# A change to a kernel

A Trainium2 kernel in Tile. Each change is traced through the code before it is run; then its result is given, and at the end why.

## The inputs

From the reference program:

~~~python
D_MODEL = 1024
BATCH = 1
SEQ = 512
DEPTH = 2
GRID_W = 64
CTX_LEN = 256
EPS = 1e-6
N_BRANCH = 4
BRANCH_W = D_MODEL // 2
CHUNK = GRID_W
CONV_W = 4
CONV_LEFT = 2
RG_W = BRANCH_W
RG_BLOCKS = 8
RG_BW = RG_W // RG_BLOCKS
RG_C = 8.0
GLA_H = 4
GLA_DK = BRANCH_W // (2 * GLA_H)
GLA_DV = BRANCH_W // GLA_H
GLA_RANK = 16
GLA_GATE_NORM = 16.0
HG_H = 4
HG_DK = 128
HG_DV = BRANCH_W // HG_H
ML_H = 4
ML_DK = BRANCH_W // ML_H
ML_DV = BRANCH_W // ML_H
N_GROUPS = 4
EXPERTS_PER_GROUP = 4
N_EXPERTS = N_GROUPS * EXPERTS_PER_GROUP
TOP_K = 2
D_EXPERT = D_MODEL // 2
MOE_BLOCK = 128
IN_WIDTH = sum(w for _, w in IN_PARTS)
kernel_name = 'hybrid_bidir_recurrent_hmoe_dit'
~~~

The reference program's inputs, by name, type and shape:

~~~text
x: float32 [1, 512, 1024]
c: float32 [1, 1024]
ctx: float32 [1, 256, 1024]
c_ctx: float32 [1024]
ada_w: float32 [2, 1024, 6144]
ada_b: float32 [2, 6144]
norm_mix_g: float32 [2, 1024]
norm_ffn_g: float32 [2, 1024]
w_in: float32 [2, 1024, 7216]
rg_conv_w: float32 [2, 4, 512]
rg_conv_b: float32 [2, 512]
rg_gate_w: float32 [2, 2, 2, 8, 64, 64]
rg_gate_b: float32 [2, 2, 2, 512]
rg_lambda: float32 [2, 2, 512]
gla_w_lr: float32 [2, 2, 16, 256]
gla_b_lr: float32 [2, 2, 256]
gla_norm_g: float32 [2, 128]
hgrn_lb_logits: float32 [2, 2, 512]
hgrn_norm_g: float32 [2, 128]
ml_conv_w: float32 [2, 4, 1024]
ml_conv_b: float32 [2, 1024]
ml_gate_b: float32 [2, 2, 2, 4]
ml_norm_g: float32 [2, 128]
w_branch: float32 [2, 4, 512, 1024]
w_merge: float32 [2, 1024, 4096]
b_merge: float32 [2, 4096]
w_out: float32 [2, 1024, 1024]
moe_w_group: float32 [2, 1024, 4]
moe_b_group: float32 [2, 4]
moe_w_expert: float32 [2, 1024, 16]
moe_b_expert: float32 [2, 16]
moe_w1: float32 [2, 16, 1024, 512]
moe_w3: float32 [2, 16, 1024, 512]
moe_w2: float32 [2, 16, 512, 1024]
final_norm_g: float32 [1024]
~~~

## The kernel

This version passes the check below. Parts that the changes do not touch are left out, as marked.

~~~python
from contextlib import ExitStack, nullcontext
import concourse.bass as bass
import concourse.tile as tile
from concourse import mybir
F32 = mybir.dt.float32
R32 = mybir.dt.float32r
BF16 = mybir.dt.bfloat16
I32 = mybir.dt.int32
AF = mybir.ActivationFunctionType
A = mybir.AluOpType
AX = mybir.AxisListType
PSUM = bass.MemoryType.PSUM
DRAM = bass.MemoryType.DRAM
ET = mybir.EngineType
D = 1024
KD = 8
NCTX = 256
NLAT = 512
TOK = NCTX + NLAT
NCH = TOK // 128
# ... lines 21 to 36 left out
PIN = (14, 0)
SLOTS = ((9, 10, 11, 0, 1, 2, 3, 4, 5, 6, 7, 8), (9, 10, 11, 6, 7, 8, 0, 1, 2, 3, 4, 5))
DPOS = 6
LA = (2, 1)
NF, NG = 1, 0
FZ = ((0, 0, 0, 0), (0, 0, 0, 0))
NA0, NA1 = 12 - NF - sum(FZ[0]), 8 - NG - sum(FZ[1])
# ... lines 44 to 50 stand in the diff
INFO = mybir.DependencyInfo(mybir.DependencyClass.Sync, mybir.DependencyReason.DATA)
YP = 5
HP = 0
XP = 4
MS = ('PE',)
# ... lines 56 to 73 left out
    def tile(self, shape, dt=F32, name="", tag=None, bufs=1):
        n = 1
        for d in shape[1:]:
            n *= d
        w = n if dt != BF16 else (n + 1) // 2
        if self.off + w > TW:
            self.cur, self.off = self.k.t(), 0
        v = self.cur[: shape[0], self.off : self.off + w]
        self.off += w
        if dt != F32:
            v = v.bitcast(dt)[:, :n]
        if len(shape) == 3:
            v = v.rearrange("p (a b) -> p a b", b=shape[2])
        elif len(shape) == 4:
            v = v.rearrange("p (a b c) -> p a b c", b=shape[2], c=shape[3])
        return v
class Kern:
# ... lines 91 to 97 left out
        self.V, self.S, self.G, self.T = nc.vector, nc.scalar, nc.gpsimd, nc.tensor
        self.cst = ctx.enter_context(tc.tile_pool(name="cst", bufs=1))
        self.wp = ctx.enter_context(tc.tile_pool(name="wp", bufs=1))
        self.dr = ctx.enter_context(tc.tile_pool(name="dr", bufs=1, space=DRAM))
        self.ps = ctx.enter_context(tc.tile_pool(name="ps", bufs=1, space=PSUM))
        self.n = 0
    def nm(self, s):
        self.n += 1
        return f"{s}{self.n}"
    def psum(self, tag):
        bufs = {"mm": 4, "sc": 2, "oo": 2}[tag]
        return self.ps.tile([128, 512], F32, name=self.nm(tag), tag=tag, bufs=bufs)
    def ct(self, shape, dt=F32, name="c"):
        return self.cst.tile(shape, dt, name=self.nm(name))
    def t(self, dt=F32):
# ... lines 113 to 118 stand in the diff
        if isinstance(bias, float) and bias not in (0.0, 1.0):
            bias = self.bias_col(bias)[: out.shape[0]]
        return self.S.activation(out, in_, func, bias=bias, scale=scale)
    def bias_col(self, v):
        if v not in self.bcols:
# ... lines 124 to 127 left out
    def consts(self):
        G, V = self.G, self.V
# ... lines 130 to 155 left out
        for d in (0, 1):
# ... lines 157 to 160 left out
            self.big.append(m)
        self.mk = self.ct([128, TOK + 1], name="mk")
        G.memset(self.mk, 1.0)
        G.memset(self.mk[:, 0 : TOK : 128], 0.0)
        G.memset(self.mk[:, TOK : TOK + 1], 0.0)
# ... lines 166 to 170 left out
        for d in (0, 1):
# ... lines 172 to 175 left out
            self.seld.append(m)
    def params(self, l, rows, rb):
        ins, G, V, T = self.ins, self.G, self.V, self.T
# ... lines 179 to 196 left out
        G.dma_start(rb, ins["b_merge"][l].rearrange("(t q) -> t q", q=128))
# ... lines 198 to 203 left out
        T.transpose(pt2[:, :32], rb, self.ident[:32, :32])
# ... lines 205 to 208 left out
    def params2(self, l, P):
        ins, G, V = self.ins, self.G, self.V
# ... lines 211 to 218 left out
        self.act(w[:, 1], w[:, 1], AF.Exp)
# ... lines 220 to 238 left out
        if l == 1:
            z = x[:, 40:48]
            V.tensor_tensor(z, P["lb", 1], P["lb", 0], A.subtract)
            self.act(z, z, AF.Exp)
# ... lines 243 to 257 left out
        mb = self.ct([128, 20], name="moeb")
        dq.dma_start(mb[:, 0:4], ins["moe_b_group"][l].unsqueeze(0).to_broadcast([128, 4]))
        dq.dma_start(mb[:, 4:20], ins["moe_b_expert"][l].unsqueeze(0).to_broadcast([128, 16]))
        P["moeb"] = mb
    def rsqrt(self, pool, x, n, scale):
        V = self.V
# ... lines 264 to 273 left out
    def rsqrt_act(self, pool, x, n, scale, site):
# ... lines 275 to 277 left out
        self.act(w[:, 0, :n], x, AF.Sqrt, scale=scale, bias=EPS)
# ... lines 279 to 281 left out
        return self.wp.tile([128, WT], dt, name=self.nm("w"), tag="w", bufs=9)
    def split(self, raw, eng=None, tile=None):
# ... lines 284 to 288 left out
        (eng or self.V).tensor_tensor(lo, raw, h.bitcast(F32), A.subtract)
# ... lines 290 to 315 left out
    def vproj(self, l, col, tiles, aug=False):
# ... lines 317 to 329 left out
    def evac(self, dst, outs, toks, func=AF.Copy, scale=1.0, bias=0.0, t0=0):
        for o, (a, n) in zip(outs, toks):
            self.act(dst[:, a - t0 : a - t0 + n], o, func, scale=scale, bias=bias)
    def ada_init(self, pool):
        T, V = self.T, self.V
# ... lines 335 to 347 left out
        self.cc = self.ct([128, KD, 2], name="cc")
        V.tensor_copy(self.cc, s.rearrange("p (w k) -> p k w", w=2))
# ... lines 350 to 353 left out
        V.tensor_copy(self.ccs[:, :, 0:2], self.cc)
        V.tensor_tensor(self.ccs[:, :, 32:34], self.cc, self.ccs[:, :, 0:2].bitcast(F32), A.subtract)
# ... lines 356 to 359 left out
    def ada(self, n, P, split=None):
        for l, g in self.jobs[:n]:
            b = self.wp.tile([2, 512], F32, name=self.nm("ab"), tag="ab", bufs=3)
            self.G.dma_start(b, self.ins["ada_b"][l][g * 512 : g * 512 + 512].unsqueeze(0).to_broadcast([2, 512]))
# ... lines 364 to 367 left out
    def ada_fill(self, n, P):
        for _ in range(n):
            l, g = self.jobs.pop(0)
            sl = slice(g * 512, g * 512 + 512)
            b = self.wp.tile([2, 512], F32, name=self.nm("ab"), tag="ab", bufs=3)
            self.G.dma_start(b, self.ins["ada_b"][l][sl].unsqueeze(0).to_broadcast([2, 512]))
            raws = []
            for q in range(4):
# ... lines 376 to 378 left out
                raws.append(raw)
            ps = self.psum("mm")[:2]
            yield
            for k in range(KD):
                self.T.matmul(ps, self.cc[:, k], raws[k // 2][:, k % 2 * 512 : k % 2 * 512 + 512], start=k == 0, stop=k == KD - 1)
                yield
            self.done.append((l, P[l], g, b, ps))
# ... lines 386 to 388 left out
    def fill_end(self):
        list(self.fgen)
        for l, P, g, b, ps in self.done:
            self.V.tensor_tensor(b, ps, b, A.add)
            self.ada_tail(l, P, g, b)
    def ada_sum(self, n, P):
        T, V = self.T, self.V
        for _ in range(n):
            l, g = self.jobs.pop(0)
            nv = 1 if l == 1 and g > 3 else 2
            b = self.wp.tile([2, 512], F32, name=self.nm("ab"), tag="ab", bufs=3)
            self.G.dma_start(b, self.ins["ada_b"][l][g * 512 : g * 512 + 512].unsqueeze(0).to_broadcast([2, 512]))
            acc = self.mx.tile([128, 2, 512], F32, name=self.nm("acc"), tag="acc", bufs=1)
            for k in range(KD):
                raw = self.mt()
                self.nc.sync.dma_start(raw, self.ins["ada_w"][l][128 * k : 128 * k + 128, g * 512 : g * 512 + 512])
                for w in range(nv):
                    c = self.cc[:, k, w : w + 1]
# ... lines 407 to 424 left out
    def ada_mm(self, l, g, b, tile, parts, kw=2):
        T, V = self.T, self.V
        sl = slice(g * 512, g * 512 + 512)
        ps = self.psum("mm")[:34, :]
        for q in range(8 // kw):
# ... lines 430 to 434 left out
            for kk in range(kw):
                k = kw * q + kk
                for i, z in enumerate(zs):
                    c = self.ccs[:, k] if hi else self.cc[:, k]
                    T.matmul(ps if hi else ps[:2], c, z[:, kk * 512 : kk * 512 + 512],
# ... lines 440 to 443 left out
    def ada_tail(self, l, P, g, b):
# ... lines 445 to 458 left out
        if part == 4:
            gr = self.wp.tile([2, 512], F32, name=self.nm("ab"), tag="ab", bufs=3)
            self.G.dma_start(gr, self.ins["norm_ffn_g"][l][512 * h : 512 * h + 512].unsqueeze(0).to_broadcast([2, 512]))
# ... lines 462 to 464 left out
    def modrow(self, dst, l, part, which):
        self.nc.sync.dma_start(dst, self.mod[l][which, part * D : part * D + D].unsqueeze(0).to_broadcast([128, D]))
    def blank(self, yb, u2d, r=4):
        n = yb.shape[0] // 128
        if self.zr < n:
# ... lines 470 to 474 left out
            self.G.dma_start(dst, z.unsqueeze(1).to_broadcast([128, 2 * r, 512]))
            self.zr += r
    def pick(self, dst, yb, gi, q, add=False):
        kw = dict(compute_op=A.add) if add else {}
        self.G.indirect_dma_start(out=dst, out_offset=None, in_=yb, in_offset=bass.IndirectOffsetOnAxis(ap=gi[:, q : q + 1], axis=0), **kw)
    def mixin(self, pool, yb, gi, hm):
# ... lines 481 to 487 left out
        for tags in (("yo", "yo"), ("xh", "xl"), ("xh", "xl")):
            yt.append(tuple(pool.tile([128, D], F32, name=self.nm("yt"), tag=tag, bufs=2) for tag in tags))
# ... lines 490 to 496 left out
    def carry(self, xs, tag="mm", ps=None):
        st = ps is None
        ps = ps or [self.psum(tag) for _ in (0, 1)]
# ... lines 500 to 509 left out
    def norm_mix(self, l, pool, h1):
        V, S, G, T = self.V, self.S, self.G, self.T
        AB = self.AB[l]
        H, yt, g2 = self.mix
        uh = self.b24(R32).rearrange("p (k t) -> p k t", t=TOK)
        ul = self.b24(R32).rearrange("p (k t) -> p k t", t=TOK)
# ... lines 516 to 528 left out
        def rsq(c):
            rs = self.rsqrt_act(pool, st[:, c : c + 2], 2, 1.0 / D, 'nm')
            dg = []
            for j in (0, 1):
                d = pool.tile([128, 128], F32, name=self.nm("dgr"), tag="dgr", bufs=6)
                V.tensor_scalar(d, self.ident, rs[:, j : j + 1], None, A.mult)
                dg.append(d)
            dgs[c] = dg
        def norm(c):
# ... lines 538 to 540 left out
            for a in range(0, KD, 2):
# ... lines 542 to 546 left out
                for i in (0, 1):
# ... lines 548 to 551 left out
                    else:
                        self.act(u[:, s], pt[:, s], AF.Identity, scale=AB[:, w, 0, k : k + 1], bias=AB[:, w, 1, k : k + 1])
                uv = u.rearrange("p (k t) -> p k t", t=256)
                S.copy(uh[:, a : a + 2, ts], uv)
                (V if a in TU else G).tensor_tensor(ul[:, a : a + 2, ts], uv, uh[:, a : a + 2, ts].bitcast(F32), A.subtract)
# ... lines 557 to 561 left out
    def first_norm(self, pool, X, c, xt=None):
        V, S, T = self.V, self.S, self.T
        if xt is None:
            xt = pool.tile([128, KD, TOK], F32, name="xt")
# ... lines 566 to 586 left out
    def first_mod(self, xt, k0):
        V, S, G = self.V, self.S, self.G
        AB = self.AB[0]
        if k0 == 0:
            self.u = [self.b24(R32).rearrange("p (k t) -> p k t", t=TOK) for _ in (0, 1)]
        uh, ul = self.u
        for k in range(k0, k0 + 4):
            self.act(xt[:, k, :NCTX], xt[:, k, :NCTX], AF.Identity, scale=AB[:, 1, 0, k : k + 1], bias=AB[:, 1, 1, k : k + 1])
            V.tensor_scalar(xt[:, k, NCTX:], xt[:, k, NCTX:], AB[:, 0, 0, k : k + 1], AB[:, 0, 1, k : k + 1], A.mult, A.add)
            S.copy(uh[:, k], xt[:, k])
            (G if k % 2 else V).tensor_tensor(ul[:, k], xt[:, k], uh[:, k].bitcast(F32), A.subtract)
    def yout(self, y, src, i, keep=None):
        if i >= (4 if keep is None else keep):
# ... lines 600 to 602 left out
    def newy(self, l, br):
        n = TOK - self.chunks(l)[0][0]
        return self.dr.tile([4, 128, n], F32, name=f"y{l}{br}")
    def yload(self, l, y):
        t0 = self.chunks(l)[0][0]
        n = TOK - t0
        v = self.b24(R32).rearrange("p (a k t) -> p a k t", a=2, t=TOK)
        for i in range(4):
            for a, m in self.chunks(l):
# ... lines 612 to 618 left out
                self.V.tensor_tensor(v[:, 1, i, a : a + m], tm, h.bitcast(F32), A.subtract)
# ... lines 620 to 623 left out
    def rg(self, l, P):
        V, S, G, T = self.V, self.S, self.G, self.T
        toks = self.chunks(l)
        t0 = toks[0][0]
        n = TOK - t0
        gw = self.ins["rg_gate_w"][l]
        y = self.newy(l, 0)
        def first(f):
            self.step("rg")
            bd = self.t()[:, :512].rearrange("p (g n) -> p g n", n=128)
            G.memset(bd, 0.0)
            for h in (0, 1):
                G.dma_start(bd[64 * h : 64 * h + 64, :, 64 * h : 64 * h + 64],
# ... lines 637 to 644 left out
            xb = self.tt()
            cw = P["rg_conv_w"]
            self.act(cv[:, :771], xp[:, :771], AF.Identity, scale=cw[:, f : f + 1], bias=P["rg_conv_b"][:, f : f + 1])
# ... lines 648 to 652 left out
            z = self.tt()[:, :n]
            o = self.proj(self.wload(self.win(l, OFF["rg_y"] + 128 * f), KD, 128), toks)
            self.evac(z, o, toks, t0=t0)
            return bd, xb, z
        cv8 = self.b24().rearrange("p (i t) -> p i t", t=TOK)
        def second(f, bd, xb, z):
            at, vt = (cv8[:, 4 * (f % 2) + 2 * i : 4 * (f % 2) + 2 * i + 2] for i in (0, 1))
# ... lines 660 to 667 stand in the diff
                        T.matmul(ps, bd[:, 2 * d + g], xb[:, a : a + nn], start=True, stop=True)
                        self.act(tg[:, a : a + nn], ps, AF.Tanh, scale=0.5, bias=P["hgate_b"][:, i : i + 1])
                    th.append(tg)
                p4, m4 = (P[k][:, 4 * d + f : 4 * d + f + 1] for k in ("p4sp", "m4sp"))
                self.act(at[:, d], th[0], AF.Exp, scale=m4, bias=m4)
                self.act(th[0], th[0], AF.Tanh, scale=p4, bias=p4)
# ... lines 674 to 676 left out
                bv.append(th[1])
# ... lines 678 to 685 left out
            g1 = self.tt()[:, :n]
# ... lines 687 to 692 left out
        st = [first(0), first(1)]
        for f in range(4):
            second(f, *st[f])
            if f < 2:
                st.append(first(f + 2))
# ... lines 698 to 704 stand in the diff
        grp = self.groups(l)
        sts = []
        for d in (0, 1):
            c3 = ch3(cc[d])
            e = 127 if d == 0 else 0
            x = self.tt()
            V.tensor_tensor(ch3(x), c3[:, :, e : e + 1].to_broadcast([128, NCH, 128]), c3, A.subtract)
            self.act(x, x, AF.Exp, scale=sg)
            V.tensor_tensor(x, x, kk[d], A.mult)
            dec = self.mx.tile([128, NCH], F32, name=self.nm("dc"), tag="dc", bufs=4)
            self.act(dec.unsqueeze(2), c3[:, :, e : e + 1], AF.Exp, scale=sg)
            kt = self.tt()
# ... lines 717 to 721 left out
            st = self.tt()
            order = ((0, 1, 2, 3, 4, 5), (1, 0, 5, 4, 3, 2))[d]
            for i in range(5):
                c, nx = order[i], order[i + 1]
                ps = self.psum("sc")
                for p0, K, h in heads:
                    T.matmul(ps[p0 : p0 + K, :128], kt[:, c * 128 + p0 : c * 128 + p0 + K], vs[h][:, c * 128 : c * 128 + 128],
# ... lines 729 to 734 left out
            sts.append(st)
        ss = [self.tt() for _ in heads]
        def prod(kx, qx):
            res = []
            for hi, (p0, K, h) in enumerate(heads):
                for c0, n in grp:
                    ps = self.psum("sc")
                    for j in range(n):
                        s = slice((c0 + j) * 128, (c0 + j) * 128 + 128)
                        T.matmul(ps[:, j * 128 : j * 128 + 128], kx[p0 : p0 + K, s], qx[p0 : p0 + K, s], start=True, stop=True)
                    yield hi, c0, n, ch3(ps[:, : n * 128])
        for d in (0, 1):
# ... lines 747 to 753 stand in the diff
            self.act(x1[:, t0:], x1[:, t0:], AF.Exp, scale=sg)
            V.tensor_tensor(x1[:, t0:], x1[:, t0:], q[:, t0:], A.mult)
            G.tensor_tensor(x2[:, t0:], x2[:, t0:], kk[d][:, t0:], A.mult)
            for hi, c0, n, ps in prod(x2, x1):
                dst = ch3(ss[hi])[:, c0 : c0 + n]
                m = self.dgm[bd, d].unsqueeze(1).to_broadcast([128, n, 128])
# ... lines 760 to 762 left out
                    tm = self.t()
                    tv = ch3(tm[:, : n * 128])
                    V.tensor_tensor(tv, ps, m, A.mult)
                    G.tensor_tensor(dst, dst, tv, A.add)
        B = bd
# ... lines 768 to 798 stand in the diff
            os.append(o)
            for c0, n in grp:
                ps = self.psum("oo")
                for j in range(n):
                    c = c0 + j
                    s = slice(c * 128, c * 128 + 128)
                    po = ps[:, j * 128 : j * 128 + 128]
# ... lines 806 to 812 stand in the diff
        V = self.V
        self.step("gate")
        toks = self.chunks(l)
        t0 = toks[0][0]
        gt = self.tt()[:, : TOK - t0]
        po = self.proj(self.wload(self.win(l, gate_col), KD, 128), toks)
        for p, (a, m) in zip(po, toks):
# ... lines 820 to 826 left out
    def finish(self, l, o, hg, gt, y, i, keep=None):
        V, S, G, T = self.V, self.S, self.G, self.T
        toks = self.chunks(l)
        t0 = toks[0][0]
        n = TOK - t0
        nc_ = n // 128
        ov = o[:, t0:]
        sq = self.tt()[:, :n]
        S.activation(sq, ov, AF.Square)
        ss = self.mx.tile([128, NCH], F32, name=self.nm("fs"), tag="fs", bufs=2)
        V.tensor_reduce(ss[:, :nc_], sq.rearrange("p (c i) -> p c i", i=128), AX.X, A.add)
        rs = self.rsqrt(self.mx, ss[:, :nc_], nc_, 1.0 / 128)
# ... lines 839 to 849 left out
    def later(self, f):
        next(f)
        self.pf.append(f)
# ... lines 853 to 856 left out
    def cumsum(self, dst, src, d, rows=128):
        mk = self.mk[:rows]
        if d == 0:
            self.V.tensor_tensor_scan(dst, mk[:, 0:TOK], src, 0.0, A.mult, A.add)
        else:
            self.V.tensor_tensor_scan(dst[:, ::-1], mk[:, TOK:0:-1], src[:, ::-1], 0.0, A.mult, A.add)
    def small_in(self, l, P):
        V, S, G, T = self.V, self.S, self.G, self.T
# ... lines 865 to 870 left out
        tmp = self.mx.tile([128, KD, 16], F32, name=self.nm("tif"), tag="tif", bufs=1)
# ... lines 872 to 879 left out
        lr = self.tt()[:32]
        for p, (a, n) in zip(o, self.ALL):
            S.copy(lr[:, a : a + n], p[0:32])
        rp = self.mx
        row = lambda nm: self.tt()[:8]
        mg = P["mlg"]
        i8, sp, e8 = row("i8"), row("sp"), row("e8")
        for p, (a, n) in zip(o, self.ALL):
            s = slice(a, a + n)
            V.tensor_scalar(i8[:, s], p[32:40], mg[:, 0:1], None, A.add)
            S.activation(sp[:, s], p[64:72], AF.Relu, scale=-1.0, bias=mg[:, 2:3])
            S.activation(e8[:, s], p[64:72], AF.Abs, bias=mg[:, 1:2])
        S.activation(e8, e8, AF.Exp, scale=-1.0)
# ... lines 893 to 899 stand in the diff
        self.cumsum(cf, nf, 0, 8)
        self.cumsum(cb, nf, 1, 8)
        s0, s1 = self.seld
        mp = self.mx.tile([8, 2, NCH], F32, name=self.nm("mp"), tag="mp", bufs=1)
        V.memset(mp, 0.0)
        m3f = mf.rearrange("p (c i) -> p c i", i=128)
        m3b = mb.rearrange("p (c i) -> p c i", i=128)
# ... lines 907 to 910 left out
        for a, b in ((mf, mb), (cf, cb), (mp[:, 0], mp[:, 1])):
            V.tensor_scalar(a, a, s0, None, A.mult)
            V.scalar_tensor_tensor(a, b, s1, a, A.mult, A.add)
        rt = self.tt()[:40]
        G.memset(rt, 0.0)
        V.tensor_tensor(rt[0:8], i8, cf, A.subtract)
        S.activation(rt[32:40], mf, AF.Exp, scale=-1.0)
        V.tensor_tensor(mf, mf, cf, A.subtract)
        V.tensor_tensor(cb.rearrange("p (c i) -> p c i", i=128), mp[:, 0].unsqueeze(2).to_broadcast([8, NCH, 128]),
                        mf.rearrange("p (c i) -> p c i", i=128), A.subtract)
        S.activation(cb, cb, AF.Exp)
        dm = self.dr.tile([2, 8, TOK], F32, name=f"mlr{l}")
        G.dma_start(dm[0], mf)
        G.dma_start(dm[1], cb)
        return lr, rt, dm
    def small_cols(self, rt):
        V, T = self.V, self.T
# ... lines 928 to 930 left out
        col = self.mx.tile([128, NCH, 40], F32, name=self.nm("colt"), tag="colt", bufs=1)
        V.tensor_copy(col.rearrange("p c i -> p (c i)"), pt[:, : NCH * 40])
        return col
    def gla_qkv(self, l, p):
        vs = [self.tt(), self.tt()]
        self.vproj(l, OFF["gla_v"] + 256 * p, vs)
        yield
        k = self.tt()
# ... lines 939 to 942 left out
        q = self.tt()
# ... lines 944 to 946 left out
        self.qkv = q, k, vs
    def gla(self, l, P, lr, pre):
        V, S, G, T = self.V, self.S, self.G, self.T
        y = self.newy(l, 1)
        wl = self.t()[:32, :512].rearrange("p (d n) -> p d n", d=2)
        G.memset(wl, 0.0)
        for d in (0, 1):
            G.dma_start(wl[16 * d : 16 * d + 16, d], self.ins["gla_w_lr"][l][d])
        for p in (0, 1):
# ... lines 956 to 964 stand in the diff
                    T.matmul(ps, wl[:, d, 128 * p : 128 * p + 128], lr[:, a : a + n], start=True, stop=True)
# ... lines 966 to 979 stand in the diff
                self.later(self.finish(l, os[j], P["hgla_norm_g"], gt[j], y, 2 * p + j))
            yield y
    def hgrn(self, l, P):
        V, S, G, T = self.V, self.S, self.G, self.T
        y = self.newy(l, 2)
        vs = {}
        for h in range(4):
            if h % 2 == 0:
                vs = {h: self.tt(), h + 1: self.tt()}
                self.vproj(l, OFF["hg_i"] + 128 * h, [vs[h], vs[h + 1]])
            q = self.tt()
            x = self.tt()
# ... lines 992 to 994 left out
            o = self.proj(self.wload(self.win(l, OFF["hg_q"] + 128 * h), KD, 128), tq)
            for p, (a, n) in zip(o, tq):
                s = slice(a, a + n)
                self.act(q[:, s], p, AF.Tanh, scale=0.5)
# ... lines 999 to 1006 stand in the diff
                if d == FP[l] - 1:
                    self.flush()
                i = 4 * d + h
                if l == 0:
# ... lines 1011 to 1013 left out
                kk.append(k)
            for d in (0, 1):
                x = self.tt()
                self.act(x, kk[d], AF.Ln, scale=-(1.0 - 2.0 ** -24), bias=1.0)
                c = self.tt()
# ... lines 1019 to 1025 stand in the diff
        V, S, G, T = self.V, self.S, self.G, self.T
        y = self.newy(l, 3)
        col = col[0]
        cw, cbias = P["ml_conv_w"], P["ml_conv_b"]
        W = 129
        grp = ((0, 3), (3, 3)) if l == 0 else ((2, 2), (4, 2))
        t0 = self.chunks(l)[0][0]
        vs = {}
        for h in range(4):
            if h % 2 == 0:
                vs = {}
                for j in (h, h + 1):
                    vs[j] = self.t()[:, : NCH * W]
                    G.memset(vs[j].rearrange("p (c i) -> p c i", i=W)[:, :, 128:129], 1.0)
                self.vproj(l, OFF["ml_v"] + 128 * h, [vs[h], vs[h + 1]], aug=True)
            v = vs[h]
            qk = []
            for g, nm in ((0, "ml_q"), (1, "ml_k")):
# ... lines 1044 to 1058 left out
                xb, th = self.tt(), self.tt()
                self.act(cv[:, e:771], xp[:, e:771], AF.Identity, scale=cw[:, f : f + 1], bias=cbias[:, f : f + 1])
# ... lines 1061 to 1066 left out
                S.activation(th[:, b:], xb[:, b:], AF.Tanh, scale=0.5)
                if g == 0:
                    V.tensor_scalar(xb[:, b:], xb[:, b:], 0.25 * 128 ** -0.5, None, A.mult)
                V.scalar_tensor_tensor(xb[:, b:], th[:, b:], 1.0, xb[:, b:], A.add, A.mult)
                qk.append(xb)
# ... lines 1072 to 1080 stand in the diff
                    s = slice(c * 128, c * 128 + 128)
                    V.scalar_tensor_tensor(e[:, s], mb[:, s], col[:, c, r : r + 1], self.big[d], A.subtract, A.max)
                S.activation(e, e, AF.Exp, scale=-1.0)
                es.append(e)
                wis.append(wi)
                kts.append(mb)
# ... lines 1087 to 1096 left out
            sts = []
            for d in (0, 1):
# ... lines 1099 to 1110 left out
                sts.append(st)
                G.tensor_tensor(wis[d][:, t0:], wis[d][:, t0:], q[:, t0:], A.mult)
            o = self.tt()
# ... lines 1114 to 1121 left out
            for c0, n in grp:
                for d in (0, 1):
                    po = self.psum("oo")[:, : n * W]
                    for j in range(n):
# ... lines 1126 to 1128 left out
                        pc = po[:, j * W : j * W + W]
                        T.matmul(pc, es[d][:, s], v[:, c * W : c * W + W], start=True, stop=first)
                        if not first:
                            T.matmul(pc, wis[d][:, s], sts[d][:, c * W : c * W + W], start=False, stop=True)
                    dn = self.mx.tile([128, 4], F32, name=self.nm("dn"), tag="dn", bufs=3)[:, :n]
                    p3 = po.rearrange("p (c i) -> p c i", i=W)
# ... lines 1135 to 1146 left out
    def merge(self, l, P, br, y, acd, fin):
        V, S, G = self.V, self.S, self.G
        toks = self.chunks(l)
        t0 = toks[0][0]
        y = self.yload(l, y)
        for nt in range(8):
# ... lines 1153 to 1157 left out
            for pg, po, (a, n) in zip(g, o, toks):
# ... lines 1159 to 1163 left out
                self.act(m, pg, AF.Tanh, scale=0.5, bias=P["hb_merge"][:, i : i + 1])
                V.scalar_tensor_tensor(m, m, 1.0, po, A.add, A.mult)
# ... lines 1166 to 1170 left out
    def outproj(self, l, P, fin, hsrc, hm, rows, ep):
        V, S, G, T = self.V, self.S, self.G, self.T
# ... lines 1173 to 1178 left out
        t0 = c0 * 128
        ah, al = (z[:, : KD * (TOK - t0)].rearrange("p (k t) -> p k t", k=KD) for z in (b0, b1))
        if l == 0:
            Hall = b2
        else:
            Hall = self.mx.tile([128, nt * D], F32, name="h2")
        H = lambda c: Hall[:, c * D : c * D + D]
        for k in range(KD):
# ... lines 1187 to 1189 left out
            V.scalar_tensor_tensor(al[s], f, 0.5, ah[s].bitcast(F32), A.mult, A.subtract)
# ... lines 1191 to 1201 left out
        V.tensor_tensor(wrs[:, :, 32:52], wr, wrs[:, :, 0:20].bitcast(F32), A.subtract)
        tail = [self.tt().rearrange("p (c d) -> p c d", d=256) for _ in range(0, nt, 3)]
        def HA(c, cg):
            if cg == 3:
                return tail[c // 3][:, c % 3]
            return H(c)[:, :TOK] if cg is None else H(c)[:, 256 * cg : 256 * cg + 256]
        pk = self.psum("sc")
        for w in ws:
            for k in range(KD):
                T.matmul(pk[:, 20 * w : 20 * w + 20], self.AF[l][:, w, 1, k : k + 1].to_broadcast([128, 128]), wr[:, k],
# ... lines 1212 to 1216 left out
        for w in ws:
            a, b = (0, 2) if w else ((2, 6) if l == 0 else (0, 4))
            V.tensor_copy(kb[:, a:b], kc[:, w].unsqueeze(1).to_broadcast([128, b - a, 20]))
        ee = wt_[:52, 600:620]
        V.memset(ee, 0.0)
        for a in (0, 32):
            V.tensor_copy(ee[a : a + 20], self.ident[a : a + 20, a : a + 20])
# ... lines 1224 to 1226 left out
        def logits(cg, parts):
            for i in parts:
                (a, n), pl = self.chunks(l)[i], pls[i]
                for k in (2 * cg, 2 * cg + 1):
# ... lines 1231 to 1235 left out
                    V.tensor_tensor(ul, pt, uh.bitcast(F32), A.subtract)
# ... lines 1237 to 1241 left out
        for cg in range(4):
            s = slice(256 * cg, 256 * cg + 256)
            g1 = [rows[w, 2, TOK][:, s] if cg < 3 else rows[w, 2, 256] for w in ws]
# ... lines 1245 to 1265 left out
            if cg < 3:
                for c in range(nt):
                    G.tensor_tensor(HA(c, cg), H(c)[:, s], rows[1 if c0 + c < 2 else 0, 4, TOK][:, s], A.mult)
            self.early = True
            for _ in range(EU[l][cg]):
                next(ep)
# ... lines 1272 to 1274 left out
        lgT = self.tt()[:52]
# ... lines 1276 to 1279 left out
        rr = self.rsqrt_act(self.mx, rs[:, :nt], nt, 1.0 / D, 'op')
        V.tensor_copy(rs[:, :nt], rr)
        lg = self.rt.tile([128, nt, 20], F32, name=self.nm("lg"), tag="lg", bufs=1)
        pt = self.psum("sc")
        for j in range(nt):
            a = (c0 + j) * 128
            em = T.matmul(pt[:, j * 20 : j * 20 + 20], lgT[:, a : a + 128], ee, start=True, stop=True)
        with self.tc.issue_after(em.ins):
            self.fill(FS[l][1])
        V.tensor_tensor(lg, pt[:, : nt * 20].rearrange("p (j n) -> p j n", n=20), rs[:, :nt].unsqueeze(2).to_broadcast([128, nt, 20]), A.mult)
        la = V.tensor_tensor(lg, lg, kb, A.add)
        self.after = (lc.ins, la.ins)
        return HA, rs, lg
    def ffn_rows(self, l):
        rows, rest, n = {}, None, 0
        for w in (0, 1) if l == 0 else (0,):
            for part in (2, 4, 3):
                if n % 3 == 0:
                    rest = self.t()
                a, b = self.tt(), rest[:, n % 3 * 256 : n % 3 * 256 + 256]
                n += 1
                for r, c, m in ((a, 0, TOK), (b, TOK, 256)):
                    c += part * D
                    self.nc.sync.dma_start(r, self.mod[l][w, c : c + m].unsqueeze(0).to_broadcast([128, m]))
                    rows[w, part, m] = r
        return rows
    def norm_ffn(self, l, HA, rs, u2d, rows):
        V, G = self.V, self.G
        c0 = self.chunks(l)[0][0] // 128
        for j in range(NCH - c0):
            w = 1 if c0 + j < 2 else 0
            u2 = self.wt()
            for s, x, m in ((slice(0, TOK), HA(j, None), TOK), (slice(TOK, D), HA(j, 3), 256)):
# ... lines 1313 to 1318 left out
    def first_max(self, rp, x, nt, g=1):
        V = self.V
        tl = lambda sh, nm: rp.tile([128, nt] + ([g] if g > 1 else []) + sh, F32, name=self.nm(nm))
        sh = list(x.shape)
# ... lines 1323 to 1325 left out
        V.tensor_tensor(oh, x, m.unsqueeze(len(sh) - 1).to_broadcast(sh), A.is_equal)
        w = self.w4.unsqueeze(1) if g == 1 else self.w4.unsqueeze(1).unsqueeze(1)
        V.tensor_tensor(oh, oh, w.to_broadcast(sh), A.mult)
        k = tl([], "fk")
        V.tensor_reduce(k, oh, AX.X, A.max)
        V.tensor_tensor(oh, oh, k.unsqueeze(len(sh) - 1).to_broadcast(sh), A.is_equal)
        return m, oh
    def route(self, l, lg):
        V, S, G, T = self.V, self.S, self.G, self.T
# ... lines 1335 to 1369 left out
        for c, oh in enumerate((oh1, oh2)):
            V.tensor_tensor(OH[:, c].rearrange("p j (g e) -> p j g e", e=4), oh,
                            ohg.unsqueeze(3).to_broadcast([128, nt, 4, 4]), A.mult)
        O = rp.tile([128, nt, 16], BF16, name=self.nm("O"))
        V.tensor_tensor(O, OH[:, 0], OH[:, 1], A.add)
        of = O.rearrange("p c i -> p (c i)")
# ... lines 1376 to 1379 left out
        T.matmul(pr, ls, of, start=True, stop=nt == 1)
# ... lines 1381 to 1388 left out
        V.tensor_tensor(cmp, c2.unsqueeze(2).to_broadcast([128, 16, 16]), c2.unsqueeze(1).to_broadcast([128, 16, 16]), A.is_gt)
# ... lines 1390 to 1405 left out
        V.scalar_tensor_tensor(r3, pr.rearrange("p (j e) -> p j e", e=16), -1.0, cp.unsqueeze(1).to_broadcast([128, nt, 16]), A.mult, A.add)
        V.scalar_tensor_tensor(ov, cp, 1.0, pc, A.add, A.subtract)
# ... lines 1408 to 1420 left out
        V.tensor_tensor(exc, inc, ovf, A.subtract)
        bc = lambda x: x.unsqueeze(1).to_broadcast([128, nt, 16])
        df = rp.tile([128, 16], F32, name=self.nm("df"))
        V.scalar_tensor_tensor(df, exc, NE + NS - 1.0, pos, A.add, A.subtract)
# ... lines 1425 to 1433 left out
        rr = rp.tile([128, n2], BF16, name=self.nm("rr"))
        t6 = rp.tile([128, n2, 16], F32, name=self.nm("t6"))
        b4 = lambda x: x.unsqueeze(1).to_broadcast([128, 2, nt, 16])
        for x, dst in ((rm, rr), (sb, bk)):
# ... lines 1438 to 1441 left out
        for c in (0, 1):
            q = slice(c * nt, c * nt + nt)
            V.tensor_tensor(o1[:, q], irb.unsqueeze(1).to_broadcast([128, nt, 128]), rr[:, q].unsqueeze(2).to_broadcast([128, nt, 128]), A.is_equal)
        oe = rp.tile([128, n2, NB], BF16, name=self.nm("oe"))
        V.tensor_tensor(oe, irb[:, :NB].unsqueeze(1).to_broadcast([128, n2, NB]), bk.unsqueeze(2).to_broadcast([128, n2, NB]), A.is_equal)
        ti = self.rt.tile([128, NB], I32, name=self.nm("ti"))
        ws = self.rt.tile([128, NB], F32, name=self.nm("ws"))
        def table(v, m):
            o2 = rp.tile([128, n2, m, NB], BF16, name=self.nm("o2"))
            V.tensor_tensor(o2, oe.unsqueeze(2).to_broadcast([128, n2, m, NB]), v.unsqueeze(3).to_broadcast([128, n2, m, NB]), A.mult)
# ... lines 1452 to 1466 left out
        V.tensor_tensor(pq, pos[0:1].unsqueeze(1).to_broadcast([1, 16, 16]), eid[0:1].unsqueeze(2).to_broadcast([1, 16, 16]), A.is_equal)
        V.tensor_tensor(pq, pq, eid[0:1].unsqueeze(1).to_broadcast([1, 16, 16]), A.mult)
# ... lines 1469 to 1473 left out
        V.tensor_tensor(ex, lg[:, :, 0:4], gmax.unsqueeze(2).to_broadcast([128, nt, 4]), A.subtract)
        S.activation(ex, ex, AF.Exp)
# ... lines 1476 to 1478 left out
        V.tensor_tensor(m2, m2, m1, A.subtract)
# ... lines 1480 to 1482 left out
        S.activation(dm, dm, AF.Exp)
# ... lines 1484 to 1490 left out
        for i in range(3):
            V.tensor_copy(w3[:, :, i], wv)
            if i < 2:
                V.tensor_tensor(wv, wv, w3[:, :, i], A.subtract)
# ... lines 1495 to 1498 left out
        ob = ir[0:1, :NO].unsqueeze(2).to_broadcast([1, NO, 16])
        rowb = lambda x: x[0:1].unsqueeze(1).to_broadcast([1, NO, 16])
# ... lines 1501 to 1510 left out
        V.scalar_tensor_tensor(gi, bz, 128.0, rr, A.mult, A.add)
        return dict(ws=ws, tl=tl, tj=tj, gi=gi, ti=ti, ei=ei, nv=nv, pe=pe, nt=nt, NO=NO, NS=NS, base=base)
    def unit(self, l):
        m, q = divmod(SLOTS[l][self.un % 12], 3)
        if self.ring[m] is None:
# ... lines 1516 to 1518 left out
    def eparts(self, l, e):
# ... lines 1520 to 1522 left out
        else:
            ws = [self.ins[k][l, bass.ds(e, 1)].rearrange("o a b -> (o a) b") for k in keys]
# ... lines 1525 to 1527 left out
        for v, k in parts:
# ... lines 1529 to 1532 left out
            self.flight.append(i.ins)
            if len(self.flight) > CAP:
                self.tc.add_manual_dep(i.ins, self.flight[-1 - CAP].name, INFO)
            us.append(u)
            yield us
    def eload(self, l, e):
        return list(self.eparts(l, e))[-1]
# ... lines 1540 to 1546 left out
    def streamed(self, l, e):
        ws = [self.ins[k][l, bass.ds(e, 1)].rearrange("o a b -> (o a) b") for k in ("moe_w1", "moe_w3", "moe_w2")]
# ... lines 1549 to 1557 left out
    def xprep(self, idx, u2d, early=False, n=128):
        V, S, T = self.V, self.S, self.T
        mp = self.mp
        x = self.wt() if early else mp.tile([128, D], F32, name=self.nm("x"), tag="x", bufs=2)
        self.xg = self.G.indirect_dma_start(out=x[:n], out_offset=None, in_=u2d, in_offset=bass.IndirectOffsetOnAxis(ap=idx, axis=0)).ins
# ... lines 1563 to 1565 left out
        for a in (0, 1):
# ... lines 1567 to 1573 left out
            with self.tc.high_priority() if HP & 4 else nullcontext():
                V.tensor_tensor(xl[:, 4 * a : 4 * a + 4, :n], pv, dh.bitcast(F32), A.subtract)
# ... lines 1576 to 1584 left out
    def block(self, xs, wcol, get, yrow, n=128):
        V, S, T = self.V, self.S, self.T
# ... lines 1587 to 1589 left out
        for m in (0, 1):
            ps = self.psum("mm")[:n]
            for q in range(4):
                wh, wl = (z.rearrange("p (k n) -> p k n", n=512) for z in get(4 * m + q))
                for kk in range(2):
                    k = 2 * q + kk
                    for i, (a, b) in enumerate(((xh, wh), (xl, wh), (xh, wl))):
                        T.matmul(ps, a[:, k], b[:, kk], start=(k == 0 and i == 0), stop=(k == 7 and i == 2))
                if 4 * m + q < 7:
                    yield 4 * m + q
            hp.append(ps)
# ... lines 1601 to 1616 left out
        with self.tc.high_priority() if HP & 1 else nullcontext():
            S.copy(hh, pv)
            V.tensor_tensor(hl, pv, hh.bitcast(F32), A.subtract)
        yield 8
        py = [self.psum("oo")[:n], self.psum("oo")[:n]]
# ... lines 1622 to 1626 left out
        if yrow is None:
            self.act(mp.tile([128, 1], F32, name=self.nm("pl"), tag="pl", bufs=1)[:n], g[:, 0:1], AF.Sqrt, scale=0.0, bias=1.0)
# ... lines 1629 to 1631 left out
        for e in (0, 1):
            s = slice(512 * e, 512 * e + 512)
            if self.g2 is None:
# ... lines 1635 to 1637 left out
        self.yq.append((yrow, yo))
    def tail(self, H, Y, fg):
        V, S = self.V, self.S
        ss = self.mp.tile([128, 3, 4], F32, name="fss")
        with self.tc.manual_schedule(engines={ET.DVE, ET.PE, ET.Activation}):
# ... lines 1643 to 1646 left out
            for j, h in enumerate(H):
                if j == 3:
                    ps.append(self.carry((h,), "oo"))
# ... lines 1650 to 1656 left out
    def fin(self, j, ss, ps, fg, h):
        V = self.V
        a = ss[:, 0, j : j + 1]
        V.tensor_tensor(a, a, ss[:, 1, j : j + 1], A.add)
        self.act(ss[:, 2, j : j + 1], a, AF.Sqrt, scale=1.0 / D, bias=EPS)
# ... lines 1662 to 1666 left out
    def parts(self):
        V, S = self.V, self.S
        py, wcol, n = self.late
        h, lo = self.wt(R32)[:n], self.wt(R32)[:n]
        hs = [slice(0, 512), slice(512, 1024)]
        if self.g2 is None:
            for e, s in enumerate(hs):
                S.activation(h[:, s], py[e], AF.Copy, scale=wcol)
            for e, s in enumerate(hs):
                V.scalar_tensor_tensor(lo[:, s], py[e], wcol, h[:, s].bitcast(F32), A.mult, A.subtract)
        else:
# ... lines 1678 to 1681 left out
            for s in hs:
                V.tensor_tensor(lo[:, s], yo[:, s], h[:, s].bitcast(F32), A.subtract)
        self.late = h, lo
    def moe(self, l, rt, pre, u2d, yb, ep, mid, post):
# ... lines 1686 to 1694 left out
        for _ in ep:
# ... lines 1696 to 1699 left out
        with tc.If(nov > 0):
            with tc.For_i(0, nov, 1) as b:
                eb = nc.values_load(ei[:, bass.ds(b, 1)], engines=[ET.SP], min_val=0, max_val=NE - 1)
# ... lines 1703 to 1770 left out
    def run(self):
# ... lines 1772 to 1789 left out
        with tc.tile_pool(name="np", bufs=1) as pool:
            self.ada_init(pool)
            bias = {}
            for g in range(4):
                bias[g] = pool.tile([2, 512], F32, name=f"ab{g}")
# ... lines 1795 to 1814 left out
        for l in (0, 1):
            with tc.tile_pool(name=f"mt{l}", bufs=1, reuse_waits="tile") as self.mtp:
                with tc.tile_pool(name=f"mx{l}", bufs=1, reuse_waits="tile") as self.mx:
# ... lines 1818 to 1853 left out
                with tc.tile_pool(name=f"hp{l}", bufs=1, reuse_waits="tile") as hp:
                    self.hx = hp.tile([128, 8 * TOK], F32, name=f"hx{l}")
                    with tc.tile_pool(name=f"mo{l}", bufs=1, reuse_waits="tile") as self.mx:
# ... lines 1857 to 1864 left out
                        ep = self.eparts(l, PIN[l])
# ... lines 1866 to 1873 left out
                    ep = self.eparts(l, PIN[l] + 1)
# ... lines 1875 to 1907 left out
~~~

## The check

Each version is built for the chip and then run in the instruction-level simulator with its race detector on. The run must end, and the outputs must be finite and agree with the reference within bounds. A version can fail by a data race, a semaphore race, a deadlock, NaN or inf, wrong values, a read of memory that it has not written, or a refusal by the build. The simulator fills memory that was never written with NaN and refuses most reads of bytes that still belong to an earlier tile. Tile gives a tile its slot at its first write; tiles of one tag take their slots in the order in which the code first writes them, while other ready work may be reordered; a deadlock over slots is found when the kernel is built.

## Change 1, to the kernel above

~~~diff
--- before.py
+++ after.py
@@ -44,7 +44,8 @@
 FILL = ((FZ[0], 0, 0, 0, 0, 0, NF, 0), (FZ[1], 0, 0, 0, 0, 0, NG, 0))
 NADA = (NA0, NA1)
 STEP = (dict(rg=3, qk=2, v=3, gate=2, merge=0), dict(rg=3, qk=2, v=1, gate=1, merge=0))
-TB = 20
+TB = 12
+PB = 4
 FA = False
 FP = (1, 2)
 CAP = 2
@@ -113,6 +114,11 @@
         return self.mx.tile([128, TW], dt, name=self.nm("t"), tag="t", bufs=self.t_bufs)
     def tt(self):
         return self.t()[:, :TOK]
+    def pair(self):
+        return self.mx.tile([128, 2, TOK], F32, name=self.nm("tp"), tag="tp", bufs=PB)
+    def cross(self, x, t0, b, w):
+        v = x[:, w, t0:]
+        return bass.AP(v.tensor, v.offset, [list(v.ap[0]), [2 * b, (TOK - t0) // (2 * b)], [b + (1 - 2 * w) * TOK, 2], [1, b]])
     def b24(self, dt=F32):
         return self.bp.tile([128, 8 * TOK], dt, name=self.nm("b"), tag="b24", bufs=3)
     def act(self, out, in_, func, scale=1.0, bias=0.0):
@@ -660,8 +666,9 @@
             bv = []
             for d in (0, 1):
                 th = []
+                tp = self.pair()
                 for g in (0, 1):
-                    tg = self.tt()
+                    tg = tp[:, g]
                     i = (2 * d + g) * 4 + f
                     for a, nn in self.ALL:
                         ps = self.psum("mm")[:, :nn]
@@ -698,7 +705,7 @@
             yield y
     def groups(self, l):
         return ((0, 3), (3, 3)) if l == 0 else ((2, 4),)
-    def gscan(self, l, q, kk, cc, sg, bd, heads, vs):
+    def gscan(self, l, q, kk, cc, sg, bd, heads, vs, kp=None):
         V, S, G, T = self.V, self.S, self.G, self.T
         ch3 = lambda x: x.rearrange("p (c i) -> p c i", i=128)
         t0 = 0 if l == 0 else 256
@@ -747,7 +754,8 @@
             B = bd // 2
             w = lambda x: x[:, t0:].rearrange("p (n i) -> p n i", i=bd)
             nb = (TOK - t0) // bd
-            x1, x2 = self.tt(), self.tt()
+            xx = self.pair()
+            x1, x2 = xx[:, 0], xx[:, 1]
             r = B - 1 if d == 0 else B
             V.tensor_tensor(w(x1), w(cc[d]), w(cc[d])[:, :, r : r + 1].to_broadcast([128, nb, bd]), A.subtract)
             self.act(x2[:, t0:], x1[:, t0:], AF.Exp, scale=-sg)
@@ -768,31 +776,25 @@
         while B <= 64:
             w = lambda x: x[:, t0:].rearrange("p (n s i) -> p n s i", s=2, i=B)
             nb = (TOK - t0) // (2 * B)
-            x1, x2 = self.tt(), self.tt()
-            rf = w(cc[0])[:, :, 0, B - 1 : B].to_broadcast([128, nb, B])
-            rb = w(cc[1])[:, :, 1, 0:1].to_broadcast([128, nb, B])
-            V.tensor_tensor(w(x1)[:, :, 0], rf, w(cc[0])[:, :, 0], A.subtract)
-            V.tensor_tensor(w(x1)[:, :, 1], rb, w(cc[1])[:, :, 1], A.subtract)
-            V.tensor_tensor(w(x2)[:, :, 0], w(cc[1])[:, :, 0], rb, A.subtract)
-            V.tensor_tensor(w(x2)[:, :, 1], w(cc[0])[:, :, 1], rf, A.subtract)
-            self.act(x1[:, t0:], x1[:, t0:], AF.Exp, scale=sg)
+            xx = self.pair()
+            x1, x2 = xx[:, 0], xx[:, 1]
+            for d, r in ((0, w(cc[0])[:, :, 0, B - 1 : B]), (1, w(cc[1])[:, :, 1, 0:1])):
+                V.tensor_tensor(self.cross(xx, t0, B, d), w(cc[d]), r.unsqueeze(3).to_broadcast([128, nb, 2, B]), A.subtract)
+            self.act(x1[:, t0:], x1[:, t0:], AF.Exp, scale=-sg)
             self.act(x2[:, t0:], x2[:, t0:], AF.Exp, scale=sg)
-            if kk[0] is kk[1]:
+            if kp is None:
                 G.tensor_tensor(x1[:, t0:], x1[:, t0:], kk[0][:, t0:], A.mult)
             else:
-                for s in (0, 1):
-                    V.tensor_tensor(w(x1)[:, :, s], w(x1)[:, :, s], w(kk[s])[:, :, s], A.mult)
+                V.tensor_tensor(w(x1), w(x1), self.cross(kp, t0, B, 0), A.mult)
             V.tensor_tensor(x2[:, t0:], x2[:, t0:], q[:, t0:], A.mult)
             for hi, c0, n, ps in prod(x1, x2):
                 m = self.lvl[B].unsqueeze(1).to_broadcast([128, n, 128])
                 V.copy_predicated(ch3(ss[hi])[:, c0 : c0 + n], m, ps)
             B *= 2
-        qe = []
+        qe = self.pair()
         for d in (0, 1):
-            x = self.tt()
-            self.act(x[:, t0:], cc[d][:, t0:], AF.Exp, scale=sg)
-            V.tensor_tensor(x[:, t0:], x[:, t0:], q[:, t0:], A.mult)
-            qe.append(x)
+            self.act(qe[:, d, t0:], cc[d][:, t0:], AF.Exp, scale=sg)
+        V.tensor_tensor(qe[:, :, t0:], qe[:, :, t0:], q[:, t0:].unsqueeze(1).to_broadcast([128, 2, TOK - t0]), A.mult)
         os = []
         for hi, (p0, K, h) in enumerate(heads):
             o = self.tt()
@@ -806,7 +808,7 @@
                     rest = [d for d in (0, 1) if c != (0, 1)[d]]
                     T.matmul(po, ss[hi][:, s], vs[h][:, s], start=True, stop=not rest)
                     for d in rest:
-                        T.matmul(po, qe[d][p0 : p0 + K, s], sts[d][p0 : p0 + K, s], start=False, stop=d == rest[-1])
+                        T.matmul(po, qe[p0 : p0 + K, d, s], sts[d][p0 : p0 + K, s], start=False, stop=d == rest[-1])
                 S.copy(o[:, c0 * 128 : (c0 + n) * 128], ps[:, : n * 128])
         return os
     def gate(self, l, gate_col, sig):
@@ -893,7 +895,7 @@
         S.activation(e8, e8, AF.Ln, bias=1.0)
         V.scalar_tensor_tensor(sp, sp, -1.0, e8, A.mult, A.subtract)
         nf = sp
-        mf, mb, cf, cb = row("mf"), row("mb"), row("cf"), row("cb")
+        mf, mb, cf, cb = (z[:8, i] for z in (self.pair(), self.pair()) for i in (0, 1))
         V.tensor_tensor_scan(mf, nf, i8, 0.0, A.add, A.max)
         V.tensor_tensor_scan(mb[:, 255::-1], nf[:, 255::-1], i8[:, 255::-1], 0.0, A.add, A.max)
         V.tensor_tensor_scan(mb[:, :255:-1], nf[:, :255:-1], i8[:, :255:-1], mb[:, 0:1], A.add, A.max)
@@ -956,9 +958,10 @@
             for _ in pre if p == 0 else self.gla_qkv(l, 1):
                 pass
             q, k, vs = self.qkv
-            cc, rr, ee = [], [], []
+            cc = []
+            rr, ee = self.pair(), self.pair()
             for d in (0, 1):
-                r, e = self.tt(), self.tt()
+                r, e = rr[:, d], ee[:, d]
                 i = 2 * d + p
                 for a, n in self.ALL:
                     ps = self.psum("mm")[:, :n]
@@ -966,14 +969,11 @@
                     self.act(r[:, a : a + n], ps, AF.Relu, scale=-1.0, bias=P["ngla_b"][:, i : i + 1])
                     self.act(e[:, a : a + n], ps, AF.Abs, bias=P["gla_b_lr"][:, i : i + 1])
                 self.act(e, e, AF.Exp, scale=-1.0)
-                rr.append(r)
-                ee.append(e)
+            self.act(ee, ee, AF.Ln, bias=1.0)
             for d in (0, 1):
-                self.act(ee[d], ee[d], AF.Ln, bias=1.0)
-            for d in (0, 1):
-                V.scalar_tensor_tensor(rr[d], rr[d], 150.0, ee[d], A.min, A.add)
-                self.cumsum(ee[d], rr[d], d)
-                cc.append(ee[d])
+                V.scalar_tensor_tensor(rr[:, d], rr[:, d], 150.0, ee[:, d], A.min, A.add)
+                self.cumsum(ee[:, d], rr[:, d], d)
+                cc.append(ee[:, d])
             gt = [self.gate(l, OFF["gla_g"] + 128 * (2 * p + j), False) for j in (0, 1)]
             os = self.gscan(l, q, (k, k), cc, -1.0 / 16.0, 16, ((0, 64, 0), (64, 64, 1)), vs)
             for j in (0, 1):
@@ -999,8 +999,9 @@
                 self.act(x[:, s], p, AF.Copy, scale=0.5 * 128 ** -0.5)
             V.scalar_tensor_tensor(q[:, t0:], q[:, t0:], 1.0, x[:, t0:], A.add, A.mult)
             kk, cc = [], []
+            kp = self.pair()
             for d in (0, 1):
-                k = self.tt()
+                k = kp[:, d]
                 self.step("qk")
                 o = self.proj(self.wload(self.win(l, OFF["hg_f"] + 512 * d + 128 * h), KD, 128), self.ALL)
                 self.evac(k, o, self.ALL, AF.Tanh, scale=0.5)
@@ -1019,7 +1020,7 @@
                 self.cumsum(c, x, d)
                 cc.append(c)
             gt = self.gate(l, OFF["hg_g"] + 128 * h, False)
-            (o,) = self.gscan(l, q, kk, cc, 1.0, 8, ((0, 128, h),), vs)
+            (o,) = self.gscan(l, q, kk, cc, 1.0, 8, ((0, 128, h),), vs, kp)
             self.later(self.finish(l, o, P["hhgrn_norm_g"], gt, y, h))
             yield y
     def mlstm(self, l, P, col, dm):
@@ -1072,9 +1073,11 @@
             q, k = qk
             gt = self.gate(l, OFF["ml_o"] + 128 * h, True)
             es, kts, wis = [], [], []
+            ep = self.pair()
             for d in (0, 1):
                 r = 4 * d + h
-                mb, wi, e = self.tt(), self.tt(), self.tt()
+                mw = self.pair()
+                mb, wi, e = mw[:, 0], mw[:, 1], ep[:, d]
                 self.nc.sync.dma_start(mb, dm[0, r : r + 1].to_broadcast([128, TOK]))
                 self.nc.sync.dma_start(wi, dm[1, r : r + 1].to_broadcast([128, TOK]))
                 for c in range(NCH):
~~~

### Trace

1. Hunks in order.
 - `TB = 12`, `PB = 4`: tag "t" loses 8 buffers; the new tag "tp" gets 4.
 - `pair()` allocates `[128, 2, TOK]` F32 from `self.mx`. `cross()` builds a raw AP over a pair.
 - `rg.second`: `tg` comes from a pair per direction.
 - `gscan`: signature gains `kp`; x1/x2 of both phases become pairs; four subtracts become two through `cross`; the x1 Exp scale changes sign; the k product goes through `cross(kp, ...)`; `qe` is one pair and its use is reindexed.
 - `small_in`: mf, mb, cf, cb come from two pairs.
 - `gla`: `rr`, `ee` become pairs, and Ln runs once.
 - `hgrn`: the two k live in `kp`. `mlstm`: `ep` holds both e; `mw` holds mb and wi.

2. Space. A pair is 2·768·4 = 6144 B, four are 24576 B. A "t" tile is TW words, and `vs[j] = self.t()[:, : NCH * W]` needs at least 6·129 = 774 words, 3096 B. Eight removed buffers give back at least 24768 B before padding. TW is in left-out lines, but growth is nil or negligible.

3. `cross`, by numbers. Take t0 = 0, b = 16, nb = 24.
 - w = 0 starts at element 0, dims [32,24],[784,2],[1,16]: first half-block from x1 at 0..15, second from 768+16..31, which is x2's second half.
 - Its last element is 23·32 + 784 + 15 = 1535, the end of the 1536-element row.
 - w = 1 starts at 768 with middle step 16−768 = −752: x2's first half, then element 16, x1's second half. Lowest element touched is 16.
 - With t0 = 256 the count is 512/32 = 16, and the ends again stay in the row.
 Partitions come from dim 0 alone, as the Trainium skill's SBUF page requires, and the later steps remain inside the row. No bounds fault here.

4. Do the signs still agree? Old x1 half 0 was rf − cc0 under Exp(sg·). New d = 0 writes cc0 − rf into x1 half 0 and x2 half 1; x1 now uses `scale=-sg`, giving the same exponent. Old x2 half 1 was cc0 − rf: unchanged. d = 1 writes cc1 − rb into x2 half 0 and x1 half 1, matching in the same way. Together the two writes cover both halves of x1 and x2 before the Exps read them. `r.unsqueeze(3)` is [128, nb, 1, 1], broadcast to [128, nb, 2, B]. Values hold.

5. `cross(kp, t0, B, 0)` reads k0 in half 0 and k1 in half 1; the old loop multiplied half s by `kk[s]`. Equal, provided left-out lines 1011–1013 update k in place. `gla` passes no kp and takes the GpSimd branch with k shared, as before. The `qe` product broadcasts q over two rows, and `qe[p0 : p0 + K, d, s]` selects the same data.

6. Pairs live in `gscan` from `gla`: `ee` holds cc throughout; `rr` ends at the cumsum; each `xx` ends at its `prod` matmuls. In `hgrn`: kp plus an xx, later qe. In `mlstm`: ep plus two mw, three. In `rg`: two per call. All within 4 in program order.

7. Now tag "t" with 12 buffers. Does `gla` at p = 0 fit? Tiles whose last reader lies ahead when the d loop over x1/x2 runs:
 - `wl`: read again at p = 1 by `T.matmul(ps, wl[:, d, 128 * p : ...], lr[:, a : a + n]...)`. 1.
 - `lr` = `self.tt()[:32]`, the other operand there. 2.
 - `q`, `k`: read in the `while B <= 64` loop, q also for qe. 4.
 - `vs`, two tiles: read by `T.matmul(po, ss[hi][:, s], vs[h][:, s]...)`. 6.
 - `gt`, two tiles, produced before `gscan` and read by `finish`. 8.
 - `sts`, two tiles from `st = self.tt()`: read by the output matmuls. 10.
 - `ss = [self.tt() for _ in heads]`, two heads: 12.
 cc and x1/x2 have moved to pairs, so they do not count. All 12 slots are taken.

8. Is another "t" needed while these twelve live? Yes: the accumulating branch has `tm = self.t()`, then `V.tensor_tensor(tv, ps, m, A.mult)` and `G.tensor_tensor(dst, dst, tv, A.add)`. The branch heading is left out, but `dst` of direction 1 must add to direction 0's, so d = 1 runs it. That is tile 13 with 12 slots. Before the change the tally was 12 + 2 (cc) + 2 (x1, x2) + 1 = 17 of 20.

9. Can reordered ready work free a slot first? Test each holder at d = 1.
 - `ss`, `vs`, `sts`: freed by output matmuls, which need the finished `ss`, which needs the add from `tm`.
 - `gt`: freed in `finish`, after the output tile.
 - `wl`, `lr`: freed at p = 1, whose results go to later pairs and whose k, q, vs are later "t" tiles.
 - `k`, `q`: their reads in the B loop go through later pairs xx16, xx32, xx64, and q also through qe. The d = 1 `prod` has 2 heads × 2 groups = 4 PSUM tiles at l = 0 on tag "sc" with 2 buffers. The first two wait on the `tv` read that waits on `tm`, so matmuls three and four cannot issue and xx of d = 1 stays held. Pair slots: ee, xx(d1), xx16, xx32, all four taken. xx16 and xx32 cannot finish `prod` because "sc" is full. xx64 gets no slot, so neither k nor q is released.
 Every holder waits on `tm` and `tm` waits on a holder: a closed cycle.

10. Could the tally be too high? `t_bufs` is set in left-out lines; the only printed constant for it is TB, and the diff trades eight of them for four pairs, so 12 is the reading. Extra holders (`rt`, a pending `finish`) would only raise the tally. At p = 1 `wl` and `lr` are gone, giving 11 with `tm` before any pending tiles, so the crossing is specific to p = 0.

11. Remaining: `hgrn` holds vs 2, q, cc 2, gt, sts 2, ss 1, tm = 10. `small_in` slices `z[:8, i]` are written by scans before their reads. The merged Ln covers both halves already written by the Exps.

12. Arithmetic and addressing survive; the riskiest access, `cross` with negative step, stays in its row. The slot shortage in `gla` at p = 0, layer 0, is independent of schedule and would be met while the kernel is built. The forecast is a slot deadlock found by the build, with the unseen setting of `t_bufs` as the main doubt.

Verdict before the run: it deadlocks (chance of passing: 12 in 100).

### Result

The version deadlocked.

~~~text
DeadlockException: Deadlock detected!
Tile ab766_5099 (needed by I-5100, InstDMACopy from kernel.py::467) is waiting for a slot of tag 'ab' of pool 'wp' (bufs=3); all of that tag's slots are held by ab281_1895, ab466_3142, ab626_4247.
Tile sc328_2142 (needed by I-2143, InstMatmult from kernel.py::751) is waiting for a slot of tag 'sc' of pool 'ps' (bufs=2); all of that tag's slots are held by sc325_2126, sc326_2131.
Tile t321_2109 (needed by I-2130, InstTensorTensor from kernel.py::769) is waiting for a slot of tag 't' of pool 'mx0' (bufs=12); all of that tag's slots are held by t217_1389, t218_1390, t251_1690, t258_1724, t259_1735, t260_1739, t266_1798, t284_1902, t292_1971, t303_2049, t314_2087, t320_2108.
Tile tp346_2224 (needed by I-2225, InstTensorTensor from kernel.py::782) is waiting for a slot of tag 'tp' of pool 'mx0' (bufs=4); all of that tag's slots are held by tp275_1866, tp327_2136, tp336_2170, tp341_2197.
Tile acc467_3144 (needed by I-3147, InstTensorScalarPtr from kernel.py::416) is waiting for a slot of tag 'acc' of pool 'mx0' (bufs=1); all of that tag's slots are held by acc282_1897.
Tile mm438_2903 (needed by I-2904, InstMatmult from kernel.py::333) is waiting for a slot of tag 'mm' of pool 'ps' (bufs=4); all of that tag's slots are held by mm434_2795, mm435_2822, mm436_2849, mm437_2876.
Tile w471_3152 (needed by I-3154, InstTensorCopy from kernel.py::294) is waiting for a slot of tag 'w' of pool 'wp' (bufs=9); all of that tag's slots are held by w429_2785, w430_2786, w432_2791, w433_2792, w442_2960, w443_2961, w454_3049, w455_3050, w470_3150.
If the tiles on a line above must be live at the same time, raise bufs= for their tag or give some of them another tag.
  line 1907, in kernel: with tile.TileContext(nc) as tc, ExitStack() as ctx:
~~~

## Trying a fix

Step 7 found the shortage of tag t but missed one holder, likely `rt` (t258_1724). Hence I-2130 already lacks t321_2109, the second `ss` tile; `tm` makes 14. Sixteen slots also leave room for pending finishes at p = 1. `PB = 2` pays; `ep`, mlstm's third pair, returns to t.

~~~diff
--- before.py
+++ after.py
@@ -45,6 +45,6 @@
 NADA = (NA0, NA1)
 STEP = (dict(rg=3, qk=2, v=3, gate=2, merge=0), dict(rg=3, qk=2, v=1, gate=1, merge=0))
-TB = 12
-PB = 4
+TB = 16
+PB = 2
 FA = False
 FP = (1, 2)
@@ -1074,9 +1074,8 @@
             gt = self.gate(l, OFF["ml_o"] + 128 * h, True)
             es, kts, wis = [], [], []
-            ep = self.pair()
             for d in (0, 1):
                 r = 4 * d + h
                 mw = self.pair()
-                mb, wi, e = mw[:, 0], mw[:, 1], ep[:, d]
+                mb, wi, e = mw[:, 0], mw[:, 1], self.tt()
                 self.nc.sync.dma_start(mb, dm[0, r : r + 1].to_broadcast([128, TOK]))
                 self.nc.sync.dma_start(wi, dm[1, r : r + 1].to_broadcast([128, TOK]))
~~~

At p = 0 `gla` needs 14 t tiles and 2 pairs; at p = 1 it needs 11, likely 16 with two pending finishes and `rt`. In program order `rg`, `small_in`, `hgrn` and now `mlstm` hold at most two pairs. Two pairs take 3072 words where four t tiles give back at least 3096, so space should fit. The risks are an unseen t tile in left-out lines and any fault in `cross` that the deadlock hid. Chance of passing: 80 in 100.

The patched version passed the check.

The pass shows that sixteen "t" slots and two pairs suffice, and that `cross` holds under the check; the patched version was not run on a chip. The patch cures the fault. The name numbers fit `rt` as the missed holder: with `lr` as t251, the printed calls of `small_in` reach 258 at `rt`. Where `rt` is last read, and the sixteen at p = 1, rest on left-out lines and stay unproven, as does the need for more than fourteen. The patch gives up `ep` as a pair and leaves two pairs in place of four.

## Why change 1 failed

The rule comes from the message: a tile waits at its first write until a slot of its tag is released, and here every release lies behind that write. I-2130 is that write for the second `ss` tile, and the paths of step 9 lead back to it rather than to `tm`; the path of `rt` rests on left-out lines. Before the change twenty slots protected these lines: the fourteen, two cc tiles, and x1 and x2 came to eighteen. The change took away eight slots but, of these eighteen, moved only those last four to pairs, which left fourteen tiles for twelve slots.

On a chip. The build stops while the instructions are being ordered, so no program exists and nothing reaches a chip.

The trace in hindsight. Steps 7 to 9 decided it: right tag and place, but the tally is one short, and the waiter and its direction are wrong.

Step 7, "two heads: 12", is false: twelve are held before the second `ss` tile, so it makes thirteen. Step 10 had only allowed for `rt`. Step 8, "That is tile 13 with 12 slots", is false: `tm` would be fourteenth, and its "17 of 20" is 18. Step 9, "The first two wait on the `tv` read that waits on `tm`", is false: the two held "sc" tiles are numbered before the direction-1 pair, so they are likely direction 0's last two. Its close, "Every holder waits on `tm` and `tm` waits on a holder", is false too: the second `ss` tile, counted there as a holder, is the waiter, and `tm` is not reached.

The result confirms step 9's four pair holders and settles step 10's doubt on `t_bufs`: bufs=12. The pass of the patched version bears out the addressing of step 3 and the values of steps 4 and 5 under the check. Step 11's `hgrn` count and step 10's p = 1 tally were not tested by themselves.

To carry over. When a change moves tiles to a new tag and cuts the old tag's `bufs`, count every old-tag tile with a use still ahead at the fullest point, including tiles returned by earlier helpers such as `rt`, and give each tile its slot at its first write in code order.
